# A change to a kernel

A Trainium2 kernel in raw Bass. Each change is traced through the code before it is run; then its result is given, and at the end why.

## The inputs

From the reference program:

~~~python
D_MODEL = 1024
BATCH = 1
SEQ = 1024
DEPTH = 1
HEAD_DIM = 64
A_GROUPS = ((128, 1), (512, 4), (2048, 16))
A_HEADS = 4
A_QKV_COLS = len(A_GROUPS) * 3 * A_HEADS * HEAD_DIM
A_OUT = A_HEADS * HEAD_DIM
B_Q_HEADS = 8
B_KV_HEADS = 2
B_GROUP = B_Q_HEADS // B_KV_HEADS
B_WINDOW = 128
B_Q_COLS = B_Q_HEADS * HEAD_DIM
B_KV_COLS = B_KV_HEADS * HEAD_DIM
M_HEADS = 4
M_HEAD_DIM = 128
M_Q_COLS = M_HEADS * M_HEAD_DIM
MEM_LEN = 256
IN_SPLITS = (A_QKV_COLS,
             A_QKV_COLS + B_Q_COLS,
             A_QKV_COLS + B_Q_COLS + B_KV_COLS,
             A_QKV_COLS + B_Q_COLS + 2 * B_KV_COLS)
IN_COLS = IN_SPLITS[-1] + M_Q_COLS
N_BRANCH = 3
D_FF = 2816
CONV_WIDTH = 3
ROPE_THETA = 500000.0
ROPE_DIM_FRAC = 4
BLOCK = 128
EPS = 1e-6
kernel_name = 'hybrid_dilated_swa_memory_convffn'
_drawn_inputs = setup_inputs
def setup_inputs(seed: int = 0) -> dict:
    key = jax.random.key(seed)
    ks = jax.random.split(key, 32)
    f32 = jnp.float32
    L = DEPTH
    def w(k, shape, fan_in):
        return jax.random.normal(k, shape, f32) * (fan_in ** -0.5)
    def gain(k, shape):
        return 1.0 + 0.02 * jax.random.normal(k, shape, f32)
    positions = (jax.random.randint(ks[2], (BATCH, 1), 0, 1024, dtype=jnp.int32)
                 + jnp.arange(SEQ, dtype=jnp.int32)[None, :])
    return {
        'x': jax.random.normal(ks[0], (BATCH, SEQ, D_MODEL), f32),
        'mem': jax.random.normal(ks[1], (BATCH, MEM_LEN, D_MODEL), f32),
        'positions': positions,
        'attn_norm': gain(ks[3], (L, D_MODEL)),
        'w_in': w(ks[4], (L, D_MODEL, IN_COLS), D_MODEL),
        'a_q_norm': gain(ks[5], (L, len(A_GROUPS), HEAD_DIM)),
        'a_k_norm': gain(ks[6], (L, len(A_GROUPS), HEAD_DIM)),
        'b_q_norm': gain(ks[7], (L, HEAD_DIM)),
        'b_k_norm': gain(ks[8], (L, HEAD_DIM)),
        'b_sinks': jax.random.normal(ks[9], (L, B_Q_HEADS), f32),
        'mem_norm': gain(ks[10], (L, D_MODEL)),
        'w_mem_kv': w(ks[11], (L, D_MODEL, 2 * M_Q_COLS), D_MODEL),
        'm_q_norm': gain(ks[12], (L, M_HEAD_DIM)),
        'm_k_norm': gain(ks[13], (L, M_HEAD_DIM)),
        'w_o_a': w(ks[14], (L, A_OUT, D_MODEL), A_OUT),
        'w_o_b': w(ks[15], (L, B_Q_COLS, D_MODEL), B_Q_COLS),
        'w_o_m': w(ks[16], (L, M_Q_COLS, D_MODEL), M_Q_COLS),
        'w_gate': w(ks[17], (L, D_MODEL, N_BRANCH * D_MODEL), D_MODEL),
        'b_gate': 0.01 * jax.random.normal(ks[18], (L, N_BRANCH * D_MODEL), f32),
        'w_out': w(ks[19], (L, D_MODEL, D_MODEL), D_MODEL),
        'ffn_norm': gain(ks[20], (L, D_MODEL)),
        'w_up': w(ks[21], (L, D_MODEL, 2 * D_FF), D_MODEL),
        'conv_w': w(ks[22], (L, CONV_WIDTH, 2 * D_FF), CONV_WIDTH),
        'conv_b': 0.01 * jax.random.normal(ks[23], (L, 2 * D_FF), f32),
        'w_down': w(ks[24], (L, D_FF, D_MODEL), D_FF),
    }
def setup_inputs(seed=0):
    import zlib
    import numpy as np
    out = dict(_drawn_inputs(seed))
    spreads = {}
    factors = {'attn_norm': 8.0,
     'a_q_norm': 8.0,
     'a_k_norm': 8.0,
     'b_q_norm': 8.0,
     'b_k_norm': 8.0,
     'b_sinks': 55.203,
     'mem_norm': 8.0,
     'm_q_norm': 8.0,
     'm_k_norm': 8.0,
     'b_gate': 33.767,
     'ffn_norm': 10.677,
     'conv_b': 20.917}
    for name, (base, spread) in spreads.items():
        noise = np.random.default_rng([zlib.crc32(name.encode()), seed]).standard_normal(out[name].shape)
        drawn = base * np.exp(spread * noise) if base else spread * noise
        out[name] = jnp.asarray(drawn.astype(out[name].dtype))
    for name, factor in factors.items():
        out[name] = (out[name] * factor).astype(out[name].dtype)
    return out
~~~

## The kernel

This version passes the check below. Parts that the changes do not touch are left out, as marked.

~~~python
import math
from collections import namedtuple
from contextlib import ExitStack
import concourse.bass as bass
import numpy as np
from concourse import mybir
F32 = mybir.dt.float32
F32R = mybir.dt.float32r
I32 = mybir.dt.int32
ALU = mybir.AluOpType
ACT = mybir.ActivationFunctionType
AX = mybir.AxisListType
P = 128
EPS = 1e-6
MASKED = 1e30
START_MIN = 3e38
ROPE_THETA = 500000.0
ROT = 16
HALF = ROT // 2
STAGES = [
# ... lines 21 to 29 left out
KIND = [STAGES[s][0] for s, _ in JOBS]
# ... lines 31 to 102 left out
for _j in range(NJ + LAG + 1):
    _pairs = [n for n, (j, _) in enumerate(PAIRS) if j == _j - LAG]
# ... lines 105 to 116 left out
def parts(j):
# ... lines 118 to 126 left out
    total = sum(cost[p] for p, _ in order)
    steps, run, k = [], 0, 0
    for part, slice_ in order:
        run += cost[part]
        ended = []
        while k < 8 and 8 * run >= (k + 1) * total:
            ended.append(k)
            k += 1
# ... lines 135 to 141 stand in the diff
    last = "b" if KIND[j] in B_BEHIND else "a"
    done = []
    for part, k, ended in parts(j):
        done += [8 * (JOBS[j][0] + 1) + k] if part == last else []
        if step in ended:
            return done
        if ended:
# ... lines 149 to 153 left out
def layer(nc, x, mem, positions, attn_norm, w_in, a_q_norm, a_k_norm, b_q_norm, b_k_norm, b_sinks,
          mem_norm, w_mem_kv, m_q_norm, m_k_norm, w_o_a, w_o_b, w_o_m, w_gate, b_gate, w_out,
          ffn_norm, w_up, conv_w, conv_b, w_down, out):
    S, D = x.shape[1], x.shape[2]
# ... lines 158 to 164 left out
    with ExitStack() as whole:
        def sb(name, shape, dt=F32, ctx=whole):
            return ctx.enter_context(nc.sbuf_tensor(name, shape, dt))
        def sem(name):
            return whole.enter_context(nc.semaphore(name))
        ps = whole.enter_context(nc.psum_tensor("ps", [P, 8, 512], F32))
        act_hi = sb("act_hi", [P, NK, S], F32R)
        act_lo = sb("act_lo", [P, NK, S], F32R)
        ident = sb("ident", [P, P])
        ident_ready = sem("ident_ready")
# ... lines 175 to 221 left out
        input_projections(nc, x_t, mem_t, positions, attn_norm, w_in, a_q_norm, a_k_norm, b_q_norm,
                          b_k_norm, b_sinks, mem_norm, w_mem_kv, m_q_norm, m_k_norm, w_gate, w_raw, first_gate,
                          first_gate_in, stats_dram, factor_dram, ps, act_hi, act_lo, ident, ident_ready, half_power, attn_out,
                          mem_parts, gathered_odd, ahead)
        ffn = feed_forward(nc, sem, w_up, w_down, out_t, ps, act_hi, act_lo, attn_out, attn_lo, staging, taps, ffn_area,
                           late_slot, f_hi, f_lo, t_all, s1_odd, f_in, edge, blocks)
        gates_and_outputs(nc, x_t, w_gate, b_gate, w_o_a, w_o_b, w_o_m, w_out, ffn_norm, conv_w, conv_b, w_up, ps,
                          act_hi, act_lo, ident, half_power, attn_out, attn_hi, attn_lo, first_gate, first_gate_in,
# ... lines 230 to 244 left out
def input_projections(nc, x_t, mem_t, positions, attn_norm, w_in, a_q_norm, a_k_norm, b_q_norm, b_k_norm,
                      b_sinks, mem_norm, w_mem_kv, m_q_norm, m_k_norm, w_gate, w_raw, first_gate, first_gate_in, stats_dram, factor_dram, ps, act_hi, act_lo,
                      ident, ident_ready, half_power, attn_out, mem_parts, gathered_odd, ahead):
    NK, S = act_hi.shape[1], act_hi.shape[2]
    NX = 10
    inv_d = 1.0 / (NK * P)
    with ExitStack() as ctx:
        def sb(name, shape, dt=F32):
            return ctx.enter_context(nc.sbuf_tensor(name, shape, dt))
        def sem(name):
            return ctx.enter_context(nc.semaphore(name))
# ... lines 256 to 262 left out
        rope_cos = sb("rope_cos", [P, 3, 8, ROT])
        rope_sin = sb("rope_sin", [P, 3, 8, ROT])
# ... lines 265 to 276 left out
        prob = sb("prob", [P, 4, 2, 256])
# ... lines 278 to 280 left out
        rope_a = sb("rope_a", [P, 10, ROT])
        rope_b = sb("rope_b", [P, 10, ROT])
        head_ss = sb("head_ss", [P, 2, 10])
        head_rstd = sb("head_rstd", [P, 2, 10])
        small = sb("small", [P, 2, 20])
        parity = sb("parity", [P, 2])
        pos_i = sb("pos_i", [P, 3, 8], I32)
# ... lines 288 to 293 stand in the diff
        x_in = [sem(f"x_in{n}") for n in range(6)]
        pos_in, const_in = sem("pos_in"), sem("const_in")
        masks_built = sem("masks_built")
# ... lines 297 to 303 stand in the diff
        proj_done, sq_done, ss_done, rstd_done, normed, roped = (
            sem(n) for n in ("proj_done", "sq_done", "ss_done", "rstd_done", "normed", "roped"))
        v_done, turned, q_done, k_done = (sem(n) for n in ("v_done", "turned", "q_done", "k_done"))
        scored, min_done, exp_done, prob_done, prob_turned, prob_copied, pv_done, o_done, sink_gap, sink_exp = (
            sem(n) for n in ("scored", "min_done", "exp_done", "prob_done", "prob_turned", "prob_copied",
                             "pv_done", "o_done", "sink_gap", "sink_exp"))
        stats_out, stats_in, shift_ready, shift_exp, factors_ready, factors_out, factor_used = (
# ... lines 311 to 315 left out
        dve_chain, act_chain, pool_chain = sem("dve_chain"), sem("act_chain"), sem("pool_chain")
        PB, TQ, SC, PT, OB = 2, 3, 4, 6, 7
        def proj_a(j):
            return ps[:, j % 2, :]
        proj_b = ps[:, PB, 0:256]
        def x_half(n, h):
            return ps[:, (SC + h, PT + h)[n % 2] if n < 4 else TQ, :]
        scores = ps[:, SC:SC + 2, :].rearrange("p e (u n) -> p u e n", u=2)
        prob_turn = ps[:, PT, :].rearrange("p (e b n) -> p e b n", e=2, b=2)
# ... lines 325 to 342 left out
        def x_parts(n):
            if n < 8:
                return act_hi[:, :, n * P:(n + 1) * P], act_lo[:, :, n * P:(n + 1) * P]
            return tuple(mem_parts[:, p + n - 8, :].rearrange("p (k n) -> p k n", n=P) for p in (2, 0))
        def x_split(eng, n):
            even = sum(x_low_on_pool(m) for m in range(n))
            if even:
# ... lines 350 to 356 stand in the diff
            eng.tensor_tensor(lo, x_slot[n].rearrange("p (k n) -> p k n", n=P), hi.bitcast(F32), ALU.subtract
                              ).then_inc(x_lo_pool if x_low_on_pool(n) else x_lo_dve, 1)
        def w_split(eng, n):
            on_pool, on_dve = low_count(n)
            eng.wait_ge(w_lo_pool, on_pool)
            if on_dve:
                eng.wait_ge(w_lo_dve, on_dve)
        def w_low(eng, n):
            na, nb = STAGES[n // 8][4:6]
            eng.wait_ge(w_hi_done, n + 1)
            eng.tensor_tensor(w_lo[:, n % 8, 0:na + nb], raw(n)[:, 0:na + nb],
                              w_hi[:, n % 8, 0:na + nb].bitcast(F32), ALU.subtract
                              ).then_inc(w_lo_pool if low_on_pool(n) else w_lo_dve, 1)
# ... lines 370 to 387 left out
        def count_b(n):
            return sum(KIND[j] == "B" for j, _ in PAIRS[:n])
        def count_bm(n):
            return sum(KIND[j] != "A" for j, _ in PAIRS[:n])
        def prob_of(n, u):
            return prob[:, 2 * (n % 2) + u, :, :]
# ... lines 394 to 408 left out
        def _(sp):
            def load_x(n):
                sp.dma_start(x_slot[n], x_t[n] if n < 8 else mem_t[n - 8]).then_inc(x_in[X_GROUP[n]], 16)
            def load_slice(n):
                kind, _, _, col, na, nb, _ = STAGES[n // 8]
                src = w_mem_kv if kind in ("memk", "memv") else w_in
                k = n % 8
                if raw_before(n) is not None:
# ... lines 417 to 430 stand in the diff
                                     (384, b_q_norm[0]), (448, b_k_norm[0]), (512, m_q_norm[0]), (640, m_k_norm[0])):
                        sp.dma_start(gains[:, off:off + src.shape[0]], src.partition_broadcast(P)).then_inc(const_in, 16)
                    sp.dma_start(neg_sink[:, :], b_sinks[0].partition_broadcast(P)).then_inc(const_in, 16)
# ... lines 434 to 446 stand in the diff
            load_constants()
            for n in range(4, 8):
                load_x(n)
            def reorder_stats():
                sp.wait_ge(exp_done, 2 * pairs_before(last_job_of[3] + 1))
                sp.dma_start(stats_dram[0].rearrange("(t p) c -> p t c", p=P), stats[:, 0]).then_inc(stats_out, 16)
                for b in range(2):
# ... lines 454 to 470 left out
            for n in range(8, 8 * len(STAGES)):
# ... lines 472 to 485 left out
                load_slice(n)
# ... lines 487 to 490 left out
            sp.wait_ge(w_used, 8 * len(STAGES))
            for p, e in ((0, 1), (1, 0), (1, 1), (2, 0)):
                load_w_up(sp, w_gate, ahead.area, p, e, ahead.f_in)
        @block.gpsimd
        def _(pool):
            chain = [0]
            def link(ins):
# ... lines 498 to 516 stand in the diff
                link(pool.tensor_scalar(row_rstd[:, n:n + 1], row_sums[:, n:n + 1], inv_d, EPS, ALU.mult, ALU.add))
                pool.tensor_tensor(row_rstd[:, n:n + 1], row_rstd[:, n:n + 1], half_power[:, 0:1],
                                   ALU.pow).then_inc(x_rstd, 1)
            def norm_and_rope(j):
                s, t = JOBS[j]
                kind, order, g = STAGES[s][:3]
                if kind not in QK_KINDS:
                    return
# ... lines 525 to 527 left out
                link(pool.tensor_scalar(head_rstd[:, i % 2, 0:nh], head_ss[:, i % 2, 0:nh], 1.0 / dh, EPS,
                                        ALU.mult, ALU.add))
# ... lines 530 to 537 left out
                for h0, h1, off in parts:
                    ins = pool.tensor_tensor(buf[:, h0:h1, :], buf[:, h0:h1, :],
                                             gains[:, off:off + dh].unsqueeze(1).to_broadcast([P, h1 - h0, dh]), ALU.mult)
# ... lines 541 to 545 left out
                if kind == "A" and g == 0 and t == 0:
                    pool.wait_ge(rope_ready, 1)
                cos = rope_cos[:, order, t, :].unsqueeze(1).to_broadcast([P, nh, ROT])
                sin = rope_sin[:, order, t, :].unsqueeze(1)
                link(pool.tensor_tensor(rope_a[:, 0:nh, :], buf[:, :, 0:ROT], cos, ALU.mult))
                link(pool.tensor_tensor(rope_b[:, 0:nh, 0:HALF], buf[:, :, HALF:ROT],
                                        sin[:, :, 0:HALF].to_broadcast([P, nh, HALF]), ALU.mult))
                link(pool.tensor_tensor(rope_b[:, 0:nh, HALF:ROT], buf[:, :, 0:HALF],
                                        sin[:, :, HALF:ROT].to_broadcast([P, nh, HALF]), ALU.mult))
                pool.tensor_tensor(buf[:, :, 0:ROT], rope_a[:, 0:nh, :], rope_b[:, 0:nh, :],
                                   ALU.add).then_inc(roped, 1)
            def gather_low(j):
                gather_from(pool, j)
# ... lines 559 to 567 stand in the diff
            for j in range(NJ + LAG + 1):
                if 0 <= j - 1 < NJ:
# ... lines 570 to 577 stand in the diff
                    gather_low(j + 1)
            pool.wait_ge(ahead.blocks.w_hi_done, gate_cast(0, 1))
            pool.tensor_tensor(ahead.plain_lo[:, 1, :], ahead.area[:, 3, :], second_hi.bitcast(F32), ALU.subtract
                               ).then_inc(ahead.blocks.w_lo_done, 1)
        @block.scalar
        def _(act):
            def x_high(n):
                act.wait_ge(x_gained, 2 * n + 2)
                if n == 8:
                    x_split(act, 4)
                act.activation(x_parts(n)[0], x_slot[n].rearrange("p (k n) -> p k n", n=P), ACT.Copy).then_inc(x_hi, 1)
            chain = [0]
            def link(ins):
                chain[0] += 1
                ins.then_inc(act_chain, 1)
                act.wait_ge(act_chain, chain[0])
            def x_square(n):
                act.wait_ge(x_in[X_GROUP[n]], 16 * X_GROUP.count(X_GROUP[n]))
# ... lines 596 to 604 stand in the diff
                if n >= 8:
                    act.wait_ge(w_used, n - 7)
                act.activation(w_hi[:, n % 8, 0:na + nb], raw(n)[:, 0:na + nb], ACT.Copy).then_inc(w_hi_done, 1)
            def squares(j):
                kind = KIND[j]
                act.wait_ge(proj_done, j + 1)
                if kind in QK_KINDS:
# ... lines 612 to 632 left out
            def copy_q(j):
# ... lines 634 to 641 left out
                scale = -(1.0 / math.sqrt(128 if kind == "M" else 64))
                act.activation(q_ring[:, j % RQ, 0:nb, :], ps[:, TQ, :].rearrange("p (b n) -> p b n", n=P)[:, 0:nb, :],
                               ACT.Copy, scale=scale).then_inc(q_done, 1)
            def exps(n):
# ... lines 646 to 648 left out
                for u in range(2):
# ... lines 650 to 652 left out
                    for e in range(2):
                        low, total = unit_stats(n, u, e)
                        src = scores[:, u, e, :] if kind == "M" else prob_of(n, u)[:, e, c0:256]
                        ins = act.activation(prob_of(n, u)[:, e, c0:256], src, ACT.Exp, bias=low, scale=-1.0, accum_out=total)
                        if e == 0:
                            link(ins)
                    ins.then_inc(exp_done, 1)
                if kind == "B":
                    act.wait_ge(sink_gap, count_b(n) + 1)
                    act.activation(small[:, n % 2, 8:12], small[:, n % 2, 8:12], ACT.Exp).then_inc(sink_exp, 1)
            def copy_probs(n, u):
                c0 = 0 if has_prev(PAIRS[n][0]) else 1
                act.wait_ge(prob_turned, 2 * n + u + 1)
# ... lines 666 to 679 stand in the diff
            x_square(3)
            for j in range(NJ + LAG + 1):
                if 0 <= j - 1 < NJ:
                    squares(j - 1)
                for n in released(j - 1, 7):
                    cast_slice(n)
                if j == NJ:
                    act.wait_ge(first_gate_in, 16)
                    act.wait_ge(w_used, 8 * len(STAGES))
                    act.activation(first_hi, first_gate, ACT.Copy).then_inc(ahead.first_hi_done, 1)
# ... lines 690 to 696 stand in the diff
                    if k in step_slices(j):
                        n = steps_before(j) + step_slices(j).index(k)
                        at(copy_probs, n - 1, 0)
                        at(exps, n)
                    if k in second_turns(j):
                        at(copy_probs, steps_before(j) + second_turns(j)[k] - 1, 1)
                    if j == 1 and k in (1, 5):
# ... lines 704 to 717 left out
        def _(dve):
            chain = [0]
            def link(ins):
                chain[0] += 1
                ins.then_inc(dve_chain, 1)
                dve.wait_ge(dve_chain, chain[0])
            def x_scale(n):
                dve.wait_ge(x_rstd, n + 1)
                dve.tensor_scalar(x_slot[n], x_slot[n], row_rstd[:, n:n + 1], None, ALU.mult).then_inc(x_scaled, 1)
            def x_gain(n, h):
                dve.wait_ge(x_turned, 2 * n + h + 1)
                if n == 0:
                    dve.wait_ge(gain_ready, 1)
# ... lines 731 to 778 stand in the diff
                    return
                i = count(QK_KINDS, j)
                nh, dh = {"memk": (4, 128), "A": (8, 64), "B": (10, 64), "M": (4, 128)}[kind]
                dve.wait_ge(sq_done, i + 1)
                if i >= 2:
                    dve.wait_ge(rstd_done, i - 1)
                dve.tensor_reduce(head_ss[:, i % 2, 0:nh], square[:, 0:nh * dh].rearrange("p (h d) -> p h d", d=dh),
                                  AX.X, ALU.add).then_inc(ss_done, 1)
            def normalise(j):
# ... lines 788 to 799 left out
                if kind == "B":
                    dve.wait_ge(v_done, count(V_KINDS, j + 1))
                    link(dve.tensor_tensor(buf[:, 0:ha, :].rearrange("p (u e) d -> p e u d", e=2),
                                           proj_a(j).rearrange("p (e u d) -> p e u d", e=2, d=dh),
                                           head_rstd[:, i % 2, 0:ha].rearrange("p (e u) -> p e u", e=2).unsqueeze(3)
                                           .to_broadcast([P, 2, 4, dh]), ALU.mult))
                else:
                    ins = dve.tensor_tensor(buf[:, 0:ha, :], proj_a(j).rearrange("p (h d) -> p h d", d=dh), rstd[:, 0:ha, :], ALU.mult)
                if kind == "B":
                    ins = dve.tensor_tensor(buf[:, ha:nh, :], proj_b[:, 0:P].rearrange("p (h d) -> p h d", d=dh),
                                            rstd[:, ha:nh, :], ALU.mult)
# ... lines 811 to 813 left out
            def copy_k(j):
# ... lines 815 to 820 left out
                bank = ps[:, TQ, :].rearrange("p (b n) -> p b n", n=P)
# ... lines 822 to 830 left out
            def minima(n):
# ... lines 832 to 837 left out
                if kind == "M":
                    dve.tensor_reduce(small[:, n % 2, 0:4].rearrange("p (u e) -> p u e", u=2), scores, AX.X, ALU.min
# ... lines 840 to 844 left out
                for u in range(2):
                    for e in range(2):
                        low, _ = unit_stats(n, u, e)
# ... lines 848 to 861 left out
            def divide(n):
# ... lines 863 to 872 left out
                for u in range(2):
                    for e in range(2):
                        i = 16 + 2 * u + e
                        ins = dve.tensor_scalar(prob_of(n, u)[:, e, c0:256], prob_of(n, u)[:, e, c0:256],
                                                small[:, n % 2, i:i + 1], None, ALU.mult)
# ... lines 878 to 880 left out
            def copy_out(n):
# ... lines 882 to 885 left out
                dve.tensor_copy(attn_out[:, rows[0]:rows[1], t * P:(t + 1) * P],
                                ps[:, OB, 0:P * (rows[1] - rows[0])].rearrange("p (u n) -> p u n", n=P)).then_inc(o_done, 1)
            def merge_factors():
# ... lines 889 to 904 left out
                for g in range(3):
                    link(dve.tensor_tensor(f[:, g], e[:, g], sums[g], ALU.mult))
# ... lines 907 to 909 left out
                for g in range(3):
                    ins = dve.tensor_tensor(f[:, g], e[:, g], total, ALU.mult)
# ... lines 912 to 914 left out
            def merge_use(m):
# ... lines 916 to 919 left out
                if g == 0:
                    dve.tensor_tensor(dst, rows, dst, ALU.mult).then_inc(factor_used, 1)
# ... lines 922 to 924 left out
                if g == 1:
                    src = src.rearrange("p (r b i) -> p b i r", r=4, b=2)[:, half]
                    rows, dst = (a.rearrange("p (i r) -> p i r", r=4) for a in (rows, dst))
                else:
                    src = src.rearrange("p (t i) -> p i t", t=8)[:, half * 64:(half + 1) * 64]
                    rows, dst = (a.rearrange("p (i t) -> p i t", t=8) for a in (rows, dst))
                dve.tensor_tensor(src, rows, src, ALU.mult).then_inc(factor_used, 1)
                dve.wait_ge(factor_used, m + 1)
# ... lines 933 to 951 stand in the diff
                lows_behind = 0 < j < NJ and KIND[j] == "M" and KIND[j - 1] == "B"
                for n in released(j - 1, 7) if not lows_behind else []:
                    w_low(dve, n)
# ... lines 955 to 971 stand in the diff
                        at(minima, n)
                        for m in released(j - 1, 7) if lows_behind and k == 0 else []:
                            w_low(dve, m)
                        at(copy_out, n - 2)
                    if (j, k) in MERGE_AT:
                        merge_use(MERGE_AT.index((j, k)))
                    for step in step_slices(j):
                        kind = KIND[j - LAG] if j - LAG < NJ else None
                        if kind in ("B", "M") and k == step + DIVIDE_BEHIND[kind]:
                            at(divide, steps_before(j) + step_slices(j).index(step))
                    if k == 0 and 0 in step_slices(j) and 0 <= j - 1 < NJ:
                        normalise(j - 1)
                    if k == 3 and j == 1:
                        for h in range(2):
# ... lines 986 to 993 stand in the diff
                        x_scale(j + 3)
                    if 0 <= j - 1 < NJ and k == turn_at(j - 1)[KIND[j - 1] == "B"]:
                        copy_k(j - 1)
                    for n in released(j, k) if k < 7 else []:
                        w_low(dve, n)
                if j == merge_from:
                    merge_factors()
        @block.tensor
        def _(pe):
            pe.wait_ge(ident_ready, 1)
            pe.wait_ge(gain_in, 32)
            pe.transpose(ps[:, OB, 0:2 * NK], gain_rows, ident[0:2 * NK, 0:2 * NK]).then_inc(gain_turned, 1)
            def turn_x(n, h):
# ... lines 1007 to 1010 left out
                    pe.wait_ge(x_gained, 2 * n - 4 + h + 1)
                elif n >= 4 and h == 0:
                    bank_free(n - 3, 0)
                elif n >= 4:
                    pe.wait_ge(x_gained, 2 * n + 1)
                for k in range(4):
                    ins = pe.transpose(x_half(n, h)[:, k * P:(k + 1) * P], x_slot[n][:, (4 * h + k) * P:(4 * h + k + 1) * P],
                                       ident[:])
# ... lines 1019 to 1024 stand in the diff
                n = 8 * s + k
                if part == "a" and k == 0:
                    if kind in ("memk", "memv"):
                        x_split(pe, NX - 1 + t)
                    elif s == 0:
                        x_split(pe, t + 1)
                    if strided(j):
                        pe.wait_ge(hi_gathered, gathers(j) + 1)
# ... lines 1033 to 1063 left out
            def turn(j, batch):
# ... lines 1065 to 1072 left out
                bank = ps[:, TQ, :].rearrange("p (b n) -> p b n", n=P)
                buf = qk[:, i % 2, :]
                if kind == "B" and batch == 1:
                    ins = pe.transpose(bank[:, 0, :], buf[:, 512:640], ident[:])
                else:
                    for b in range(4):
                        ins = pe.transpose(bank[:, b, :], buf[:, b * P:(b + 1) * P], ident[:])
# ... lines 1080 to 1108 left out
            def turn_probs(n, u):
# ... lines 1110 to 1116 left out
                for e in range(2):
                    for b in range(0 if has_prev(j) else 1, 2):
                        ins = pe.transpose(prob_turn[:, e, b, :], prob_of(n, u)[:, e, b * P:(b + 1) * P], ident[:])
                ins.then_inc(prob_turned, 1)
            def weigh_values(n):
# ... lines 1122 to 1129 left out
                for u in range(2):
                    for e in range(2):
                        for b in range(first, 2):
                            if kind == "M":
                                h = 2 * u + e
                                value = v_mem[:, b, h * P:(h + 1) * P]
                                dst = ps[:, OB, h * P:(h + 1) * P]
                            else:
                                c = 64 * (2 * u + e if kind == "A" else e)
                                value = v_ring[:, (j - 1 + b) % RK, c:c + 64]
                                dst = ps[64 * e:64 * e + 64, OB, u * P:(u + 1) * P]
# ... lines 1141 to 1143 left out
            def gate_step(n):
# ... lines 1145 to 1151 left out
                for i, (w, a) in enumerate(((first_hi, act_hi), (first_hi, act_lo), (first_lo, act_hi))):
                    ins = pe.matmul(ps[:, gate_bank_of(half), :], w[:, k, :], a[:, k, cols], start=(k == 0 and i == 0),
# ... lines 1154 to 1157 left out
            for j in range(NJ + LAG + 1):
# ... lines 1159 to 1162 left out
                for part, slice_, ended in (parts(j) if j < NJ else [(None, None, [k]) for k in range(8)]):
                    if j < NJ:
                        project(j, part, slice_)
                    for k in ended:
                        for _ in range(GATE_STEPS.get((j, k), 0)):
# ... lines 1168 to 1228 left out
def gates_and_outputs(nc, x_t, w_gate, b_gate, w_o_a, w_o_b, w_o_m, w_out, ffn_norm, conv_w, conv_b, w_up, ps,
                      act_hi, act_lo, ident, half_power, attn_out, attn_hi, attn_lo, first_gate, first_gate_in,
# ... lines 1231 to 1237 left out
    HALF = [slice(0, 512), slice(512, 1024)]
    with ExitStack() as ctx:
        def sem(name):
            return ctx.enter_context(nc.semaphore(name))
# ... lines 1242 to 1258 left out
        def turned(t):
            return ps[:, 4 + 2 * (t % 2):6 + 2 * (t % 2), :].rearrange("p b n -> p (b n)")
# ... lines 1261 to 1290 left out
        def gate_bank(p, i):
            return ps[:, gate_bank_of(gate_product(p, i) - 1), :]
        def o_bank(at):
            return ps[:, 4 + (at + 2) % 4, :]
# ... lines 1295 to 1310 left out
        def _(sp):
# ... lines 1312 to 1349 left out
            with nc.allow_non_contiguous_dma(reason="one bias or gain per partition"):
# ... lines 1351 to 1408 left out
        def _(act):
# ... lines 1410 to 1542 left out
            act.activation(taps[:].rearrange("p j n -> p (j n)"), ps[:, 0, 0:4 * TAPS], ACT.Copy).then_inc(edge.taps_ready, 1)
            ffn.scalar(act)
        @block.gpsimd
        def _(pool):
# ... lines 1547 to 1601 left out
            for t in range(NT):
# ... lines 1603 to 1607 left out
                pool.tensor_scalar(rstd[:, t:t + 1], sums[:, t:t + 1], 1.0 / D, EPS, ALU.mult, ALU.add).then_inc(x1_rs, 1)
# ... lines 1609 to 1618 left out
        def _(dve):
# ... lines 1620 to 1727 left out
            def weigh(f, b, half):
# ... lines 1729 to 1735 left out
                dve.tensor_tensor(dst, o_bank(at), gate[:, GATE_AT[b], HALF[half]], ALU.mult).then_inc(weighed, 1)
# ... lines 1737 to 1749 left out
            def gained(t):
# ... lines 1751 to 1753 left out
                dve.tensor_tensor(ffn.transposed(t), turned(t).rearrange("p (k n) -> p k n", n=P),
                                  gain.unsqueeze(2).to_broadcast([P, NK, P]), ALU.mult).then_inc(x1_gained, 1)
# ... lines 1756 to 1758 left out
            for n, (t, half) in enumerate(SUMS):
# ... lines 1760 to 1763 left out
                dve.tensor_tensor(dst, ps[:, n % 4, :], dst, ALU.add).then_inc(x1_done, 1)
# ... lines 1765 to 1771 left out
                dve.tensor_scalar(staged[:, t % 2, :], x1[:, t, :], rstd[:, t:t + 1], None, ALU.mult).then_inc(x1_scaled, 1)
# ... lines 1773 to 1775 left out
        def _(pe):
# ... lines 1777 to 1843 left out
            def turn(t):
# ... lines 1845 to 1847 left out
                for k in range(NK):
                    ins = pe.transpose(turned(t)[:, k * P:(k + 1) * P], staged[:, t % 2, k * P:(k + 1) * P], ident[:])
                ins.then_inc(x1_turned, 1)
            def share(n, k):
                t, half = SUMS[n]
                slot = WO_SLOT[half * NK + k]
                for i, (a, w) in enumerate(((act_hi, 0), (act_hi, 1), (act_lo, 0))):
                    ins = pe.matmul(ps[:, n % 4, :], a[:, k, t * P:(t + 1) * P], wo[:, slot, w, :],
# ... lines 1856 to 1876 left out
            for j in range(4):
                ins = pe.transpose(ps[:, 0, j * TAPS:(j + 1) * TAPS], taps_raw[:, j, :], ident[0:TAPS, 0:TAPS])
# ... lines 1879 to 1885 left out
def feed_forward(nc, sem, w_up, w_down, out_t, ps, act_hi, act_lo, attn_out, attn_lo, staging, taps, ffn_area, late_slot,
                 f_hi, f_lo, t_all, s1_odd, f_in, edge, blocks):
    NK, S, NT = act_hi.shape[1], act_hi.shape[2], 8
    FT = w_down.shape[1] // P
    H = S // 2
    HALF = [slice(0, H), slice(H, S)]
# ... lines 1892 to 1938 left out
    def bank(p, i):
        return ps[:, bank_of(p, i), :]
# ... lines 1941 to 1950 left out
        if part in PARTS:
# ... lines 1952 to 2098 left out
    def t_sums(dve, t):
        x2, x1 = transposed(t), transposed(t - 4)
        own = attn_out[:, t, :].rearrange("p (k n) -> p k n", n=P)
# ... lines 2102 to 2105 left out
        dve.tensor_tensor(own[:, 4:NK], x2[:, 4:NK], x2[:, 0:4], ALU.subtract).then_inc(edge.t_made, 1)
        dve.tensor_tensor(own[:, 0:4], x2[:, 0:4], x1[:, 0:4], ALU.subtract).then_inc(edge.t_made, 1)
        dve.wait_ge(edge.t_made, at + 2)
        dve.tensor_tensor(x1[:, 0:4], own[:, 4:NK], x1[:, 0:4], ALU.add).then_inc(edge.t_made, 1)
# ... lines 2110 to 2116 left out
    def scalar(act):
# ... lines 2118 to 2141 left out
        def own_tap(p, e):
# ... lines 2143 to 2156 left out
            act.activation(conv[:, e, :], u(p)[:, e, :], ACT.Identity, scale=taps[:, 2, feature:feature + 1],
# ... lines 2158 to 2257 left out
    def vector(dve):
        def other_taps(p, e):
# ... lines 2260 to 2262 left out
            dve.scalar_tensor_tensor(out=dst[:, 1:S], in0=src[:, 0:S - 1], scalar=taps[:, 1, feature:feature + 1],
                                     in1=dst[:, 1:S], op0=ALU.mult, op1=ALU.add).then_inc(tapped, 1)
            dve.wait_ge(tapped, at + 1)
            dve.scalar_tensor_tensor(out=dst[:, 2:S], in0=src[:, 0:S - 2], scalar=taps[:, 0, feature:feature + 1],
                                     in1=dst[:, 2:S], op0=ALU.mult, op1=ALU.add).then_inc(tapped, 1)
        def product(p):
            dve.wait_ge(silu_done, p + 1)
            dve.wait_ge(tapped, 4 * p + 2)
            dve.tensor_tensor(conv[:, 0, :], conv[:, 0, :], conv[:, 1, :], ALU.mult).then_inc(z_done, 1)
# ... lines 2272 to 2304 left out
        def add(h, i):
# ... lines 2306 to 2310 left out
            dve.tensor_tensor(dst, ps[:, BANK[i], :], dst, ALU.add).then_inc(y_added, 1)
# ... lines 2312 to 2380 left out
    def tensor(pe):
# ... lines 2382 to 2409 left out
        def share(h, k, i):
# ... lines 2411 to 2414 left out
            for n, (a, b) in enumerate(((0, 0), (0, 1), (1, 0))):
                ins = pe.matmul(ps[:, BANK[i], :], z[a], w[b][:, HALF[half]],
# ... lines 2417 to 2441 left out
_INS = ['x', 'mem', 'positions', 'attn_norm', 'w_in', 'a_q_norm', 'a_k_norm', 'b_q_norm', 'b_k_norm', 'b_sinks',
# ... lines 2443 to 2462 left out
~~~

## The check

Each version is built for the chip and then run in the instruction-level simulator with its race detector on. The run must end, and the outputs must be finite and agree with the reference within bounds. A version can fail by a data race, a semaphore race, a deadlock, NaN or inf, wrong values, a read of memory that it has not written, or a refusal by the build. The simulator fills memory that was never written with NaN and refuses most reads of bytes that still belong to an earlier tile. The race detector takes semaphore waits and drains, with what follows from them, as order. Queue order serves between TensorE's matmuls and transposes, except in the row-tile case below; on another engine it does not order a compute instruction's write after an earlier compute instruction's read, whatever the distance. It also counts as data races, when nothing orders them, two engines on one PSUM bank and 32-partition quadrant, reads included; two matmuls from different row tiles of one tiling mode into one bank and quadrant; and two Pool instructions in which different Q7 cores both read or both write the same 16 partitions, the cores being counted from each operand's start partition. A wait on an engine's compute instruction covers its earlier compute instructions. Most reads of SBUF or PSUM bytes last written under another tensor's name are refused, padding included.

## Change 1, to the kernel above

~~~diff
--- before.py
+++ after.py
@@ -135,7 +135,7 @@
         steps.append((part, slice_, ended))
     return steps
 def low_on_pool(n):
-    return n in (0, 2, 4, 6, 7)
+    return n in (0, 2, 4, 6)
 def released(j, step):
     if not 0 <= j < NJ or not is_last(j) or j == NJ - 1:
         return []
@@ -288,6 +288,8 @@
         pos_f = sb("pos_f", [P, 3, 8])
         freq = sb("freq", [P, HALF])
         angle = prob[:, 1, :, :].rearrange("p a b -> p (a b)")[:, 0:384].rearrange("p (s n) -> p s n", s=2)
+        pos_rows, row_pos = prob[0:8, 3, 0, 0:P].bitcast(I32), prob[0:8, 3, 1, 0:P]
+        own_signs = prob[:, 2, 1, 0:64]
         turns = prob_t[:, 0, :, :, :].rearrange("p e b n -> p (e b n)")[:, 0:384].rearrange("p (s n) -> p s n", s=2)
         merge = {n: sb(f"merge_{n}", [P, w]) for n, w in
                  (("max", 32), ("e", 96), ("total", 32), ("f", 96))}
@@ -297,7 +299,7 @@
         gain_in, gain_turned, gain_ready = sem("gain_in"), sem("gain_turned"), sem("gain_ready")
         x_sq, x_rstd, x_scaled, x_turned, x_gained, x_hi, x_lo_pool, x_lo_dve = (
             sem(n) for n in ("x_sq", "x_rstd", "x_scaled", "x_turned", "x_gained", "x_hi", "x_lo_pool", "x_lo_dve"))
-        angles_ready, sines_ready, rope_ready = sem("angles_ready"), sem("sines_ready"), sem("rope_ready")
+        pos_cast, pos_turned, angles_ready, rope_ready = sem("pos_cast"), sem("pos_turned"), sem("angles_ready"), sem("rope_ready")
         sink_ready = sem("sink_ready")
         raw_in = [sem(f"raw_in{n}") for n in range(10)]
         w_hi_done, w_lo_pool, w_lo_dve, w_used = (sem(n) for n in ("w_hi_done", "w_lo_pool", "w_lo_dve", "w_used"))
@@ -350,7 +352,7 @@
                 eng.wait_ge(x_lo_pool, even)
             eng.wait_ge(x_lo_dve, n - even)
         def x_low_on_pool(n):
-            return n % 2 == 0 and n > 0
+            return n % 2 == 0 and n > 2
         def x_low(eng, n):
             eng.wait_ge(x_hi, n + 1)
             hi, lo = x_parts(n)
@@ -417,14 +419,6 @@
                     w_split(sp, raw_before(n))
                 sp.dma_start(raw(n)[:, 0:na + nb],
                              src[0, k * P:(k + 1) * P, col:col + na + nb]).then_inc(raw_in[raw_group(n)], 16)
-            def load_positions():
-                with nc.allow_non_contiguous_dma(reason="positions, once"):
-                    p0 = positions[0]
-                    sp.dma_start(pos_i[:, 0, :], p0.rearrange("(t p) -> p t", p=P)).then_inc(pos_in, 16)
-                    for b in range(2):
-                        sp.dma_start(pos_i[:, 1, :].rearrange("p (r b) -> p b r", b=2)[:, b],
-                                      p0.rearrange("(b i r) -> b i r", b=2, r=4)[b]).then_inc(pos_in, 16)
-                    sp.dma_start(pos_i[:, 2, :], p0.rearrange("(i t) -> i t", t=8)).then_inc(pos_in, 16)
             def load_constants():
                 with nc.allow_non_contiguous_dma(reason="gains, once"):
                     for off, src in ((0, a_q_norm[0].rearrange("g d -> (g d)")), (192, a_k_norm[0].rearrange("g d -> (g d)")),
@@ -434,13 +428,10 @@
             load_x(0)
             sp.dma_start(gain_rows[0:NK, :], attn_norm[0].rearrange("(k p) -> k p", p=P)).then_inc(gain_in, 16)
             sp.dma_start(gain_rows[NK:2 * NK, :], mem_norm[0].rearrange("(k p) -> k p", p=P)).then_inc(gain_in, 16)
-            for n in range(4):
+            for n in range(2):
                 load_slice(n)
             load_x(1)
-            for n in range(4, 6):
-                load_slice(n)
-            load_positions()
-            for n in range(6, 8):
+            for n in range(2, 8):
                 load_slice(n)
             for n in (2, 3):
                 load_x(n)
@@ -498,19 +489,19 @@
                 chain[0] += 1
                 ins.then_inc(pool_chain, 1)
                 pool.wait_ge(pool_chain, chain[0])
-            link(pool.memset(ident[:], 0.0))
-            pool.affine_select(out=ident[:], in_=ident[:], compare_op=ALU.not_equal, fill=1.0, base=0,
-                               pattern=[[-1, P]], channel_multiplier=1).then_inc(ident_ready, 1)
             link(pool.memset(half_power[:], -0.5))
             freqs = np.exp(np.arange(HALF, dtype=np.float32) * np.float32(-2.0 * math.log(ROPE_THETA) / ROT))
             for f in range(HALF):
                 link(pool.memset(freq[:, f:f + 1], float(freqs[f])))
+            link(pool.memset(ident[:], 0.0))
+            pool.affine_select(out=ident[:], in_=ident[:], compare_op=ALU.not_equal, fill=1.0, base=0,
+                               pattern=[[-1, P]], channel_multiplier=1).then_inc(ident_ready, 1)
             link(pool.memset(masks[:], 0.0))
             for m, sign, base in ((0, 1, -1), (1, 1, 0), (2, -1, 0), (3, -1, 0)):
                 link(pool.affine_select(out=masks[:, m, :], in_=masks[:, m, :], compare_op=ALU.is_ge, fill=MASKED,
                                         base=base, pattern=[[sign, P]], channel_multiplier=-sign))
-            link(pool.memset(prob[:, 1, 1, 0:64], 0.0))
-            pool.affine_select(out=prob[:, 1, 1, 0:64], in_=prob[:, 1, 1, 0:64], compare_op=ALU.not_equal, fill=MASKED,
+            link(pool.memset(own_signs, 0.0))
+            pool.affine_select(out=own_signs, in_=own_signs, compare_op=ALU.not_equal, fill=MASKED,
                                base=0, pattern=[[-2, 64]], channel_multiplier=1).then_inc(masks_built, 1)
             def x_rms(n):
                 pool.wait_ge(x_sq, n + 1)
@@ -559,9 +550,8 @@
                 pool.tensor_copy(gathered(j)[:, 1], columns(act_lo, j)).then_inc(lo_gathered, 1)
             x_rms(0)
             w_low(pool, 0)
-            w_low(pool, 2)
             x_rms(1)
-            for k in (4, 6, 7):
+            for k in (2, 4, 6):
                 w_low(pool, k)
             x_rms(2)
             x_rms(3)
@@ -570,8 +560,6 @@
                     norm_and_rope(j - 1)
                 if 4 <= j + 3 < NX:
                     x_rms(j + 3)
-                if j == 1:
-                    x_low(pool, 2)
                 if 4 <= j + 2 < NX and j % 2 == 0:
                     x_low(pool, j + 2)
                 if strided(j + 1):
@@ -596,9 +584,16 @@
                 if n >= 1:
                     act.wait_ge(x_sq, n)
                 act.activation(squares_junk[:], x_slot[n], ACT.Square, accum_out=row_sums[:, n:n + 1]).then_inc(x_sq, 1)
-            def sines():
+            def rope_tables():
                 act.wait_ge(angles_ready, 1)
-                act.activation(turns[:, :, :], angle[:, :, :], ACT.Sin).then_inc(sines_ready, 1)
+                cos_v = angle[:, 0, :].rearrange("p (o f) -> p o f", f=HALF)
+                sin_v = angle[:, 1, :].rearrange("p (o f) -> p o f", f=HALF)
+                rc = rope_cos[:].rearrange("p o t f -> p (o t) f")
+                rs = rope_sin[:].rearrange("p o t f -> p (o t) f")
+                act.activation(rc[:, :, 0:HALF], cos_v, ACT.Sin)
+                act.activation(rc[:, :, HALF:ROT], cos_v, ACT.Sin)
+                act.activation(rs[:, :, 0:HALF], sin_v, ACT.Sin, scale=-1.0)
+                act.activation(rs[:, :, HALF:ROT], sin_v, ACT.Sin).then_inc(rope_ready, 1)
             def cast_slice(n):
                 _, _, _, col, na, nb, _ = STAGES[n // 8]
                 act.wait_ge(raw_in[raw_group(n)], 16 * raw_uses(n))
@@ -666,14 +661,22 @@
                 if n >= 1:
                     act.wait_ge(pv_done, n)
                 act.activation(prob_t[:, u, :, c0:2, :], prob_turn[:, :, c0:2, :], ACT.Copy).then_inc(prob_copied, 1)
+            def load_positions():
+                with nc.allow_non_contiguous_dma(reason="positions, once"):
+                    p0 = positions[0]
+                    act.dma_start(pos_rows, p0.rearrange("(t p) -> t p", p=P)).then_inc(pos_in, 16)
+                    act.dma_start(pos_i[:, 1, :].rearrange("p (b r) -> p b r", b=2),
+                                  p0.rearrange("(b i r) -> i b r", b=2, r=4)).then_inc(pos_in, 16)
+                    act.dma_start(pos_i[:, 2, :], p0.rearrange("(i t) -> i t", t=8)).then_inc(pos_in, 16)
+            load_positions()
+            x_square(0)
             act.wait_ge(gain_turned, 1)
             act.activation(norm_gain[:].rearrange("p a k -> p (a k)"), ps[:, OB, 0:2 * NK], ACT.Copy).then_inc(gain_ready, 1)
-            x_square(0)
-            for k in range(4):
+            for k in range(2):
                 cast_slice(k)
+            x_square(1)
             x_high(0)
-            x_square(1)
-            for k in range(4, 8):
+            for k in range(2, 8):
                 cast_slice(k)
             x_high(1)
             x_square(2)
@@ -690,7 +693,7 @@
                 if 4 <= j + 3 < NX:
                     x_square(j + 3)
                 if j == 1:
-                    sines()
+                    rope_tables()
                 if strided(j + 1):
                     gather_high(j + 1)
                 for k in range(8):
@@ -731,48 +734,42 @@
                 g = norm_gain[:, n // 8, 4 * h:4 * h + 4].unsqueeze(2).to_broadcast([P, 4, P])
                 dve.tensor_tensor(x_slot[n][:, 512 * h:512 * h + 512].rearrange("p (k n) -> p k n", n=P),
                                   x_half(n, h).rearrange("p (k n) -> p k n", n=P), g, ALU.mult).then_inc(x_gained, 1)
-            def angles():
-                dve.wait_ge(pos_in, 16 * 4)
+            def own_masks():
                 dve.wait_ge(masks_built, 1)
-                link(dve.tensor_reduce(parity[:, 1:2], prob[:, 1, 1, 0:64], AX.X, ALU.add))
+                link(dve.tensor_reduce(parity[:, 1:2], own_signs, AX.X, ALU.add))
                 link(dve.tensor_scalar(parity[:, 0:1], parity[:, 1:2], -1.0, MASKED, ALU.mult, ALU.add))
                 own = masks[:, 3, :].rearrange("p (i h) -> p h i", h=2)
                 for h in range(2):
-                    ins = dve.tensor_scalar(own[:, h, :], own[:, h, :], parity[:, h:h + 1], None, ALU.max)
-                    if h == 0:
-                        link(ins)
-                link(ins)
-                link(dve.tensor_copy(pos_f[:], pos_i[:]))
+                    link(dve.tensor_scalar(own[:, h, :], own[:, h, :], parity[:, h:h + 1], None, ALU.max))
+            def cast_positions():
+                dve.wait_ge(pos_in, 16 * 3)
+                dve.tensor_copy(row_pos, pos_rows).then_inc(pos_cast, 1)
+                link(dve.tensor_copy(pos_f[:, 1, :].rearrange("p (r b) -> p b r", b=2), pos_i[:, 1, :].rearrange("p (b r) -> p b r", b=2)))
+                link(dve.tensor_copy(pos_f[:, 2, :], pos_i[:, 2, :]))
+            def angles():
+                dve.wait_ge(ident_ready, 1)
+                dve.wait_ge(pos_turned, 1)
+                link(dve.tensor_copy(pos_f[:, 0, :], ps[:, TQ, 0:8]))
                 for part in range(2):
                     link(dve.tensor_tensor(angle[:, part, :].rearrange("p (o f) -> p o f", f=HALF),
                                            pos_f[:].rearrange("p o t -> p (o t)").unsqueeze(2).to_broadcast([P, 24, HALF]),
                                            freq[:].unsqueeze(1).to_broadcast([P, 24, HALF]), ALU.mult))
-            def reduce_angles():
-                magic = 1.5 * 2.0 ** 23
-                two_pi = 2.0 * math.pi
-                part1 = 6.28125
-                part2 = 507.0 / 262144.0
-                part3 = two_pi - part1 - part2
+            magic = 1.5 * 2.0 ** 23
+            two_pi = 2.0 * math.pi
+            part1 = 6.28125
+            part2 = 507.0 / 262144.0
+            part3 = two_pi - part1 - part2
+            def whole_turns():
                 link(dve.tensor_scalar(turns[:, 0, :], angle[:, 0, :], 1.0 / two_pi, 0.25, ALU.mult, ALU.add))
                 link(dve.tensor_scalar(turns[:, 0, :], turns[:, 0, :], magic, None, ALU.add))
                 link(dve.tensor_scalar(turns[:, 1, :], angle[:, 1, :], 1.0 / two_pi, magic, ALU.mult, ALU.add))
                 link(dve.tensor_scalar(turns[:, :, :], turns[:, :, :], -magic, None, ALU.add))
-                for part in (part1, part2, part3):
-                    link(dve.scalar_tensor_tensor(out=angle[:, :, :], in0=turns[:, :, :], scalar=-part, in1=angle[:, :, :],
-                                                  op0=ALU.mult, op1=ALU.add))
+            def less_turns(part):
+                link(dve.scalar_tensor_tensor(out=angle[:, :, :], in0=turns[:, :, :], scalar=-part, in1=angle[:, :, :],
+                                              op0=ALU.mult, op1=ALU.add))
+            def bounded_angles():
                 link(dve.tensor_scalar(angle[:, 0, :], angle[:, 0, :], math.pi / 2, None, ALU.add))
                 dve.tensor_scalar(angle[:, :, :], angle[:, :, :], 3.1415925, -3.1415925, ALU.min, ALU.max).then_inc(angles_ready, 1)
-            def rope_tables():
-                dve.wait_ge(sines_ready, 1)
-                cos_v = turns[:, 0, :].rearrange("p (o f) -> p o f", f=HALF)
-                sin_v = turns[:, 1, :].rearrange("p (o f) -> p o f", f=HALF)
-                rc = rope_cos[:].rearrange("p o t f -> p (o t) f")
-                rs = rope_sin[:].rearrange("p o t f -> p (o t) f")
-                link(dve.tensor_copy(rc[:, :, 0:HALF], cos_v))
-                link(dve.tensor_copy(rc[:, :, HALF:ROT], cos_v))
-                link(dve.tensor_scalar(rs[:, :, 0:HALF], sin_v, -1.0, None, ALU.mult))
-                dve.tensor_copy(rs[:, :, HALF:ROT], sin_v).then_inc(rope_ready, 1)
-                dve.wait_ge(rope_ready, 1)
             def sum_squares(j):
                 kind = KIND[j]
                 if kind not in QK_KINDS:
@@ -933,19 +930,22 @@
                 dve.tensor_tensor(dst, dst, src, ALU.add).then_inc(group_added, 1)
                 dve.wait_ge(group_added, 4 * pair + 2 * (g - 1) + half + 1)
             x_scale(0)
-            w_low(dve, 1)
+            cast_positions()
             for h in range(2):
                 x_gain(0, h)
+            w_low(dve, 1)
             x_low(dve, 0)
+            x_scale(1)
             w_low(dve, 3)
-            x_scale(1)
+            angles()
             w_low(dve, 5)
             for h in range(2):
                 x_gain(1, h)
+            w_low(dve, 7)
             x_low(dve, 1)
+            whole_turns()
             x_scale(2)
-            angles()
-            reduce_angles()
+            less_turns(part1)
             for j in range(NJ + LAG + 1):
                 if 0 <= j - 1 < NJ:
                     sum_squares(j - 1)
@@ -955,17 +955,22 @@
                 if j == NJ:
                     first_gate_low(dve)
                 if j == 1:
-                    x_scale(3)
                     for h in range(2):
                         x_gain(2, h)
-                    rope_tables()
+                    less_turns(part2)
+                    less_turns(part3)
+                    x_scale(3)
                 if j == 2:
+                    dve.wait_ge(rope_ready, 1)
                     dve.wait_ge(const_in, 16 * 7)
                     link(dve.tensor_scalar(neg_sink[:, :], neg_sink[:, :], -1.0, None, ALU.mult))
                 if 4 <= j + 2 < NX:
                     x_gain(j + 2, 0)
                 if 0 <= j - 1 < NJ and 0 not in step_slices(j):
                     normalise(j - 1)
+                if j == 1:
+                    bounded_angles()
+                    own_masks()
                 for k in range(8):
                     if k in step_slices(j):
                         n = steps_before(j) + step_slices(j).index(k)
@@ -986,8 +991,8 @@
                             x_gain(3, h)
                     if k == 3 and 4 <= j + 2 < NX:
                         x_gain(j + 2, 1)
-                    if k == 5 and j == 1:
-                        x_low(dve, 3)
+                    if k in (2, 5) and j == 1:
+                        x_low(dve, 2 if k == 2 else 3)
                     if k == 5 and 4 <= j + 2 < NX and j % 2 == 1:
                         x_low(dve, j + 2)
                     if k == 6 and 4 <= j + 3 < NX:
@@ -1019,6 +1024,10 @@
                 ins.then_inc(x_turned, 1)
             for h in range(2):
                 turn_x(0, h)
+            pe.wait_ge(pos_cast, 1)
+            pe.transpose(ps[:, TQ, 0:8], row_pos, ident[0:8, 0:8]).then_inc(pos_turned, 1)
+            for _ in range(12):
+                pe.transpose(ps[:, PB, 0:P], ident[:], ident[:])
             def project(j, part, k):
                 s, t = JOBS[j]
                 kind, order, _, _, na, nb, tiles = STAGES[s]
~~~

### Trace

1. Diff, in order.
- `low_on_pool`: slice 7 moves from Pool to DVE.
- New views of `prob`: `pos_rows` and `row_pos` in slot 3, `own_signs` in slot 2.
- `sines_ready` goes; `pos_cast` and `pos_turned` come.
- `x_low_on_pool`: tile 2 moves to DVE.
- SP: `load_positions` is removed and the loads of x and weight slices are reordered.
- Pool: the `freq` memsets precede `ident`; the `own_signs` address changes; the order of `w_low` and `x_rms` changes.
- ACT: `rope_tables` replaces `sines`; it issues the position DMAs; `x_square` and the casts are reordered.
- DVE: the angle work is split and interleaved; `own_masks` and `cast_positions` are new; `x_low(2)` and `w_low(7)` are added.
- PE: one transpose into bank TQ (3) and twelve into bank PB (2).

2. Does each split count match its producers? Pool issues `w_low` 0, 2, 4, 6, the new set. DVE issues 1, 3, 5, 7. For x, Pool does 4, 6, 8 through `j + 2` even. DVE does 0, 1 before the loop, 2 and 3 at j=1, and 5, 7, 9 through odd j. `x_split` with n=3 gives even=0 and waits `x_lo_dve` for 3, which DVE 0, 1, 2 supply. With n=5, even=1 and DVE needs 4: 0, 1, 2, 3. With n=10, even=3 and DVE needs 7. All match. The body of `low_count` is left out.

3. Position data. `pos_rows` is [8,128] int32, filled from "(t p) -> t p". Three DMAs add 48 to `pos_in`, and `dve.wait_ge(pos_in, 16 * 3)` takes the full sum. The Trainium skill says only the full count means the data landed; no intermediate count is waited for. `pos_i[:, 1]` is now in (b r) order, and the cast reads (b r) and writes (r b), so `pos_f[:, 1]` equals the old layout. `pos_f[:, 2]` is unchanged. Entry [p, t] of the transpose is position t*128+p, the old value. Each of the three parts of `pos_f` is written before `angles` multiplies it, and each write is linked. The values are small integers, exact in fp32.

4. Is the new transpose legal? Its input has 8 partitions, its identity is [8,8], and its output is [128,8] fp32 in PSUM. `ident_ready` was waited for at the top of PE. `row_pos` is guarded by `pos_cast`. DVE reads the result after `pos_turned`.

5. Can bank 3 collide? After this transpose, PE writes bank 2, then turns x 1 to 3 into banks 4 to 7 and projects into 0, 1 and 2. The next TQ users are `turn` (needs `normed` or `roped`) and `turn_x(4)`, whose scaled input DVE makes later. DVE's read in `angles` is linked and precedes both producers, so their semaphores cover it. The twelve dummies in PB have no reader. They are ordered with the later projection by TensorE queue order. They use all 128 rows, so no second row tile appears.

6. `freq` reaches DVE how? The old code used `masks_built`. `angles` now waits `ident_ready`. The `freq` memsets, each linked, stand before `ident`, so that wait covers them. `half_power` is also before it. `own_masks` waits `masks_built`, after which `own_signs` and `masks` are complete.

7. Overlaps in `prob`. `angle` takes 384 elements of slot 1: all of row 0 and 128 of row 1. The old sign pattern sat there; since `own_masks` now runs after the angles, it would have been overwritten, but it is in slot 2, row 1. `pos_rows` and `row_pos` are different rows of slot 3. Later probabilities in slots 2 and 3 belong to n=1. The PE read of `row_pos` is covered by `pos_turned`, the DVE reads by links.

8. Does ACT's read of `angle` precede the rewrite of slot 1? `exps` and DVE writers could touch it at n=0. DVE has `dve.wait_ge(rope_ready, 1)` at j=2. `rope_ready` is on the last of four Sin instructions and covers the earlier three. ACT's own `exps` needs DVE's minima first, so it inherits the order, provided the first pair is no earlier than j=2; `LAG` is left out. `turns` in `prob_t` is last read by `less_turns(part3)`, linked, before `angles_ready`; ACT's `copy_probs` comes after that wait.

9. Values: cos is Sin of the shifted angle, copied to both halves. Sine's first half uses `scale=-1.0`, and the clamp to 3.1415925 is symmetric, so the input stays in range and the sign is right. Pool waits `rope_ready` at its first rope use. The reduction's sequence part1, part2, part3, add, clamp is intact.

10. Cycle at j=1? DVE does `sum_squares(0)`, `x_gain(2)`, two reductions, `x_scale(3)`, `normalise(0)`, then `bounded_angles`. ACT does `squares(0)` before `rope_tables`, so `sq_done` is available. Pool's rstd precedes its rope wait. `normalise(0)` would close a cycle if it needed something from ACT's k loop; the `v_done` wait printed is for kind B. Job 0 appears to be A, since Pool's sole `rope_ready` wait is at A, g=0, t=0; `STAGES` is left out. `x_scale(3)` needs `x_rms(3)`, which Pool does before its loop.

11. `x_low(2)` at k=2 waits `x_hi` 3. ACT's cast needs `x_gained` 6, given before the k loop. The ACT line at `k in (1, 5)` probably carries these; its body is left out. `x_low(3)` follows `x_gain(3)` at k=3, as before.

12. Start-up order. DVE: scale 0, cast, gain 0 (needs `gain_ready`; ACT gives it after `x_square(0)` without DVE help), `w_low(1)` (cast 1 done before `x_square(1)`), `x_low(0)` (ACT's `x_high(0)` needs only gained 2). ACT's `x_square(1)` needs only the load and its own `x_square(0)`. `x_scale(1)` needs Pool's `x_rms(1)`, behind `w_low(pool, 0)`, which needs cast 0. PE waits for `pos_cast`, given before `x_gain(0)`. No loop. Bank 7, holding the gain transpose, is reused by `turn_x(1, 1)`, which needs `x_scale(1)`, after DVE's `gain_ready` wait.

13. The narrow place: `w_low(dve, 7)` follows `x_gain(1, h)`, which waits `x_turned` 4. PE waits for slice 7's low part in `project(0, ...)`. If `turn_x(1, ...)` stood after slice 7, PE and DVE would block each other; in the old version Pool made slice 7 free of that. The PE call place is in left-out lines. Tile 1 must be ready for job 1, and x is turned among the k steps elsewhere, so an earlier place is likely but not shown.

14. Reuse. `w_hi` slot 7 is rewritten for n=15 only after `act.wait_ge(w_used, n - 7)`, and PE's use follows its wait for the low part. `raw` reuse passes through `w_split`. Both remain covered with DVE as the producer of slice 7.

15. Weighing: no printed race, layout error or missing writer was found. The riskiest new access is DVE's read of `ps[:, TQ, 0:8]`: `dve.wait_ge(pos_turned, 1)` orders it after PE's write, and by step 5 it precedes the DVE producers that the next TQ users wait for. The leading possible fault is the deadlock of step 13, resting on an unseen line. The forecast is a pass.

Verdict before the run: it passes the check (chance of passing: 77 in 100).

### Result

The version passed the check.

## Why change 1 passed

A near version failed with a data race:

~~~text
PsumBankConflict: PSUM bank conflict (core 0): PE WRITE(ps) and the earlier DVE READ(ps) both use PSUM bank 2, partitions 0-31, and nothing orders them: the earlier instruction is DVE instruction #11 and engine PE is only synchronized with DVE instructions through #10.
Prior Instruction I-2308 : DVE TensorCopy wait:S[pos_turned]>=1 out=[dt.float32@pos_f_set:[[24, 128], [1, 8]]] in=[dt.float32@ps_set+1024:[[4096, 128], [1, 8]]]  update:S[dve_chain]++1
[cut]
~~~

From that version to this one:

~~~diff
--- before.py
+++ after.py
@@ -750,5 +750,5 @@
                 dve.wait_ge(ident_ready, 1)
                 dve.wait_ge(pos_turned, 1)
-                link(dve.tensor_copy(pos_f[:, 0, :], ps[:, PB, 0:8]))
+                link(dve.tensor_copy(pos_f[:, 0, :], ps[:, TQ, 0:8]))
                 for part in range(2):
                     link(dve.tensor_tensor(angle[:, part, :].rearrange("p (o f) -> p o f", f=HALF),
@@ -1026,7 +1026,7 @@
                 turn_x(0, h)
             pe.wait_ge(pos_cast, 1)
-            pe.transpose(ps[:, PB, 0:8], row_pos, ident[0:8, 0:8]).then_inc(pos_turned, 1)
+            pe.transpose(ps[:, TQ, 0:8], row_pos, ident[0:8, 0:8]).then_inc(pos_turned, 1)
             for _ in range(12):
-                pe.transpose(ps[:, TQ, 0:P], ident[:], ident[:])
+                pe.transpose(ps[:, PB, 0:P], ident[:], ident[:])
             def project(j, part, k):
                 s, t = JOBS[j]
~~~

The place that could most easily break is DVE's read of the transposed positions in PSUM. `dve.wait_ge(pos_turned, 1)` orders the read after PE's write, but nothing printed makes PE wait directly for the read. What protects it is the bank.

PE wrote `ps[:, TQ, 0:8]`, bank 3. The next printed users of TQ are `turn` and `x_half(4, h)`. Both likely depend on later DVE results (`normalise`, `x_scale(4)`), issued after the linked copy; their waits are left out. The twelve dummies in `ps[:, PB, 0:P]` have no reader, and their order before later PE writes to bank 2 is queue order, which the check accepts.

The near version swapped the banks. Its message names `PE WRITE(ps)` and the DVE copy from `ps_set+1024`; 1024 / 512 is bank 2, PB. PE "is only synchronized with DVE instructions through #10", and the read is #11. The PE instruction is cut; it is likely the first projection into `proj_b`, since the dummies there went to TQ.

The deciding rule, stated by the check and the message, is that two engines on one bank and 32-partition quadrant need an order. The Trainium skill's PSUM page agrees and calls it a hardware error. No chip run is shown.

The trace in hindsight. The forecast was right. Step 5 decided it: it asked whether bank 3 can collide and found the linked read ahead of the producers of the next TQ writers. It did not say that PB would have failed. Steps 2, 8, 10, 11 and 13 rested partly on left-out lines or a guess (`low_count`, `LAG`, job 0's kind, ACT's k loop, the place of `turn_x(1, ...)`), and so did step 5 for the waits in `turn` and `turn_x`. The pass settles in the simulator the deadlock doubts of steps 10 and 13 and the order doubt of step 8.

To carry over. When a start-up result is parked in a PSUM bank for another engine to read, find the next write to that bank and check that its waits cover the read; a wait from writer to reader does not protect the read from the next write.
